# A change to a kernel

A Trainium2 kernel in raw Bass. Each change is traced through the code before it is run; then its result is given, and at the end why.

## The inputs

From the reference program:

~~~python
D_MODEL = 1024
BATCH = 1
SEQ = 1024
DEPTH = 1
CHUNK = 64
Q_BLOCK = 128
EPS = 1e-6
N_BRANCHES = 4
BRANCH_WIDTH = D_MODEL // 4
HEADS = 4
HEAD_DIM = BRANCH_WIDTH // HEADS
D_FF = 4 * D_MODEL
DN_DK = HEAD_DIM
DN_DV = HEAD_DIM
CONV_K = 4
MLA_NOPE = HEAD_DIM
MLA_ROPE = HEAD_DIM // 2
MLA_V = HEAD_DIM
MLA_Q_LORA = D_MODEL // 4
MLA_KV_LORA = D_MODEL // 8
ROPE_THETA = 10000.0
GLA_DK = HEAD_DIM // 2
GLA_DV = HEAD_DIM
GLA_RANK = 16
GLA_TAU = 16.0
FOX_DH = HEAD_DIM
IN_SIZES = (
    HEADS * (2 * DN_DK + DN_DV), HEADS * DN_DV, HEADS, HEADS,
    MLA_Q_LORA, MLA_KV_LORA, MLA_ROPE,
    HEADS * GLA_DK, HEADS * GLA_DK, HEADS * GLA_DV, HEADS * GLA_DV, GLA_RANK,
    HEADS * FOX_DH, HEADS * FOX_DH, HEADS * FOX_DH, HEADS,
)
IN_WIDTH = sum(IN_SIZES)
CTX_LEN = 256
GRID_W = 64
N_MIXERS = 4
BRANCH_W = D_MODEL // 2
MIX_W = N_MIXERS * BRANCH_W
HEAD_DIM_2 = 64
N_HEADS_A = BRANCH_W // HEAD_DIM_2
A_CONV = 4
RG_C = 8.0
B_CONV = 3
C_CONV = 31
N_IN_SLOTS = 11
def setup_inputs(seed=0):
    out = dict(first_inputs(seed))
    for name, value in second_inputs(seed + 1).items():
        if name != "x":
            out[name + "_2"] = value
    return out
def setup_inputs(seed=0):
    import zlib
    import numpy as np
    out = dict(_drawn_inputs(seed))
    spreads = {}
    factors = {'mla_q_norm': 5.526,
     'mla_kv_norm': 3.896,
     'ctx_2': 46.04,
     'mod_b_2': 3.359,
     'norm_g_2': 4.476,
     'a_br_2': 59.477,
     'a_bi_2': 42.465,
     'c_ln_g_2': 174.918,
     'c_ln_b_2': 200.0,
     'c_pw_b_2': 200.0,
     'd_b_2': 37.552,
     'd_scale_2': 8.0,
     'gla_gate_bias': 5.248,
     'c_ctx_2': 8.0}
    for name, (base, spread) in spreads.items():
        noise = np.random.default_rng([zlib.crc32(name.encode()), seed]).standard_normal(out[name].shape)
        drawn = base * np.exp(spread * noise) if base else spread * noise
        out[name] = jnp.asarray(drawn.astype(out[name].dtype))
    for name, factor in factors.items():
        out[name] = (out[name] * factor).astype(out[name].dtype)
    return out
~~~

## The kernel

This version passes the check below. Parts that the changes do not touch are left out, as marked.

~~~python
from contextlib import ExitStack
import numpy as np
import concourse.bass as bass
from concourse import mybir
F32 = mybir.dt.float32
F32R = mybir.dt.float32r
ALU = mybir.AluOpType
ACT = mybir.ActivationFunctionType
AX_X = mybir.AxisListType.X
P = 128
S = 1024
D = 1024
KT = D // P
HALF = 512
NH = S // HALF
BLK = S // P
HEADS, DH = 4, 64
CH = 64
GDK = 32
ROPE = 32
CTX = 256
EPS = 1e-6
LN_EPS = 1e-5
GRID_W = 64
# ... lines 25 to 28 left out
        self.c, self.engine, self.sem, self.base = c, engine, c.steps[engine], c.base[engine]
        self.at, self.count, self.order, n = {}, {}, [], 0
# ... lines 31 to 43 left out
    def value(self, name, k=None, i=0):
        return i * self.n + (self.base + self.place(name, k))
# ... lines 46 to 48 left out
    def step(self, name):
        assert self.order[self.next] == name, (self.engine, self.order[self.next], name)
        self.next = (self.next + 1) % self.n
        return self.sem
    def end(self, iterations=1):
        assert self.next == 0, (self.engine, self.order[self.next])
        self.c.base[self.engine] = self.base + iterations * self.n
class Core:
    def __init__(self, nc, ctx):
        self.nc, self.ctx, self.used = nc, ctx, {}
        self.steps = {e: self.sem(f"{e}_steps") for e in ("pe", "act", "vec", "pool", "dma")}
        self.base = {e: 0 for e in (*self.steps, "gemm_act", "gemm_dve")}
        self.loaded = [self.sem(f"weights_loaded_{s}") for s in range(2)]
        self.high_ready = self.sem("high_part_ready")
        self.low_ready = self.sem("low_part_ready")
        self.unit_done = self.sem("unit_multiplied")
        self.act_done = self.sem("unit_evacuated_by_act")
        self.dve_done = self.sem("unit_evacuated_by_dve")
        self.units = 0
# ... lines 68 to 70 left out
        self.parts = self.sb("weights_parts", [P, 2, 2, WK * P], F32R)
        self.psum = ctx.enter_context(nc.psum_tensor("psum", [P, 8, HALF], F32))
        self.scratch_stored = self.sem("scratch_stored")
        self.stored = 0
# ... lines 75 to 78 left out
    def sem(self, name):
        return self.ctx.enter_context(self.nc.semaphore(name))
    def sb(self, name, shape, dtype=F32, ctx=None, side="left"):
        self.used[name] = self.used.get(name, 0) + 1
        if self.used[name] > 1:
            name = f"{name}_{self.used[name]}"
        return (ctx or self.ctx).enter_context(self.nc.sbuf_tensor(name, shape, dtype,
                                                                    side=side))
    def banks(self, first, n=2):
        return self.psum[:, first:first + n, :].rearrange("p b n -> p (b n)")
# ... lines 89 to 95 stand in the diff
    c.ahead = None
    if then:
        assert n_units % 2 == 0
        c.ahead = (then[0].tensor.name, then[1], then[2])
    w = (kt + extra_kt) * P
    u0, l0 = c.units, list(c.loads)
# ... lines 102 to 111 left out
    def units(eng, body):
        whole = n_units // unroll
# ... lines 114 to 122 left out
    with nc.Block() as block:
        @block.sync
        def _(sp):
            def load(u, s, turn, q, fresh, j):
                if not fresh:
                    sp.wait_ge(c.low_ready, u + (u0 - 1))
                if not (fresh and ready):
                    sp.dma_start(c.raw[:, s, 0:w], weights[u + first]).then_inc(c.loaded[s], 16)
                if "sp" in background:
                    background["sp"](sp, q, j)
# ... lines 133 to 160 left out
            def split(u, s, turn, fresh, w=w):
                act.wait_ge(c.loaded[s], 16 * turn + 16 * (l0[s] + 1))
                if not fresh:
                    act.wait_ge(c.unit_done, u + (u0 - 1))
                nc.scalar.copy(c.parts[:, s, 0, 0:w], c.raw[:, s, 0:w]).then_inc(c.high_ready, 1)
# ... lines 166 to 174 left out
            def split(u, s, turn, fresh, w=w):
                if pool_cuts:
                    return
                dve.wait_ge(c.high_ready, u + (u0 + 1))
                nc.vector.tensor_tensor(c.parts[:, s, 1, 0:w], c.raw[:, s, 0:w],
                                        c.parts[:, s, 0, 0:w].bitcast(F32),
                                        ALU.subtract).then_inc(c.low_ready, 1)
# ... lines 182 to 190 left out
            def _(pool):
                def low(u):
                    s, n = u % 2, w if u < n_units else then[2] * P
                    pool.wait_ge(c.high_ready, u + u0 + 1)
                    nc.gpsimd.tensor_tensor(c.parts[:, s, 1, 0:n], c.raw[:, s, 0:n],
                                            c.parts[:, s, 0, 0:n].bitcast(F32),
                                            ALU.subtract).then_inc(c.low_ready, 1)
                background["pool"](*((pool, low) if pool_cuts else (pool,)))
        @block.tensor
        def _(pe):
# ... lines 201 to 214 left out
            def unit(u, s, turn, q, fresh, j):
                pe.wait_ge(c.low_ready, u + (u0 + 1))
# ... lines 217 to 223 left out
                inner = background.get("pe_inner")
                moving = (lambda k, xp, h: rhs(k, xp, h, q)) if rhs_by_unit else rhs
                mm = product(2 * s, s, 0, kt, moving, inner and (lambda k: inner(pe, q, k)))
                if extra_kt:
                    mm = product(4 + 2 * s, s, kt, extra_kt,
                                 lambda k, xp, h: extra_rhs(k, xp, h, q))
# ... lines 230 to 236 stand in the diff
        self.nc, self.c, self.t = nc, c, t
        self.weights = t["w_gate"][:, :, 0:D]
        self.out = c.sb("early_gate", [P, 2, HALF], ctx=ctx)
        self.half_done = c.sem("early_gate_half_multiplied")
        self.copied = c.sem("early_gate_half_copied")
        self.stored = [c.sem(f"early_gate_half_stored_{h}") for h in range(NH)]
        self.first, self.halves = 0, 0
    def then(self):
        return self.weights, self.first, KT
    def begin(self, n, hidden, bank, then=None):
        c = self.c
        self.ready = c.ahead is not None
        assert not self.ready or c.ahead == (self.weights.tensor.name, self.first, KT)
        assert n % 2 == 0
        self.n, self.hidden, self.bank, self.following = n, hidden, bank, then
        c.ahead = then and (then[0].tensor.name, then[1], then[2])
        self.u0, self.l0, self.f0, self.h0 = c.units, list(c.loads), self.first, self.halves
# ... lines 254 to 302 left out
        def high(u, w=D):
            s = u % 2
            act.wait_ge(c.loaded[s], 16 * (u // 2 + self.l0[s] + 1))
            if u >= 2:
                act.wait_ge(c.unit_done, self.u0 + u - 1)
            nc.scalar.copy(c.parts[:, s, 0, 0:w], c.raw[:, s, 0:w]).then_inc(c.high_ready, 1)
# ... lines 309 to 333 left out
        def low(u, w=D):
            s = u % 2
            dve.wait_ge(c.high_ready, self.u0 + u + 1)
            nc.vector.tensor_tensor(c.parts[:, s, 1, 0:w], c.raw[:, s, 0:w],
                                    c.parts[:, s, 0, 0:w].bitcast(F32),
                                    ALU.subtract).then_inc(c.low_ready, 1)
# ... lines 340 to 372 left out
    def end(self):
        assert self.planned == PORTIONS * self.n, self.planned
        for name, (program, at) in self.programs.items():
            assert at is None, (name, at)
        assert len(self.programs) == 4
# ... lines 378 to 393 left out
def vec(c, name, k=0, n=1):
# ... lines 395 to 403 left out
def store(c, eng, dram, tile):
    c.stored += 16
    eng.dma_start(dram, tile).then_inc(c.scratch_stored, 16)
# ... lines 407 to 419 left out
    dma, vecs = Steps(c, "dma", [("load", 64)]), Steps(c, "vec", [("eps", 2)])
# ... lines 421 to 423 left out
        def _(sp):
            for n, (dst, src) in enumerate((
                (c.ident, t["squares"][0]), (c.ones, t["squares"][1]),
                (c.head_ones, t["squares"][2]), (c.vectors, t["vectors"]),
            )):
                sp.dma_start(dst[:], src).then_inc(dma.sem, 16)
            sp.wait_ge(dma.sem, 64)
        @block.vector
        def _(dve):
            for n, value in enumerate((EPS, LN_EPS)):
                nc.vector.memset(c.eps[:, n:n + 1], value).then_inc(vecs.step("eps"), 1)
        @block.scalar
        def _(act):
            act.wait_ge(dma.sem, 64)
            nc.scalar.activation(c.silu[:], vec(c, "c_2", 0, 16), ACT.Silu).then_inc(
                silu.step("silu"), 1)
# ... lines 440 to 449 left out
        half = BLK // NH
        act = Steps(c, "act", [("square", half), "root", ("square_1", half), "root_1",
                               ("high", KT * NH)])
        vecs = Steps(c, "vec", ["rstd", ("scaled", half), "rstd_1", ("scaled_1", half),
                                ("low", KT * NH)])
        pes = Steps(c, "pe", [("turned", KT * NH)])
        loaded = [c.sem(f"x_blocks_loaded_{n}") for n in range(4)]
# ... lines 457 to 459 left out
        c.ahead = (t["w_in"].tensor.name, 0, KT)
        with nc.Block() as block:
            @block.sync
            def _(sp):
                for n in range(4):
                    sp.dma_start(x[:, 2 * n:2 * n + 2, :],
                                 xb[:, 2 * n:2 * n + 2, :]).then_inc(loaded[n], 16)
                for s in range(2):
                    sp.dma_start(c.raw[:, s, 0:w], t["w_in"][s]).then_inc(c.loaded[s], 16)
# ... lines 469 to 508 left out
                    v.wait_ge(act.sem, act.value("high", g))
# ... lines 510 to 525 left out
                        p.wait_ge(vecs.sem, vecs.value("low", g - 4))
# ... lines 527 to 532 left out
def project(nc, c, weights, first, n_units, hidden, out, then=None, act_epilogue=None,
            **options):
    def evacuate(act, u, s, result, act_count, dve_count, q, j):
        nc.scalar.copy(out[:, bass.ds(u, 1), :].rearrange("p a n -> p (a n)"),
                       result).then_inc(c.act_done, 1)
    gemm(nc, c, weights, n_units, KT, lambda k, part, h: hidden[:, k, part, h * HALF:(h + 1) * HALF],
         act_per_unit=1, act_epilogue=act_epilogue or evacuate, first=first, then=then, **options)
MOD_LOADS = 8
class Modulation:
    def __init__(self, c, t, ctx):
        self.c, self.t = c, t
        self.w = c.sb("mod_weights", [P, 2, 3 * D], ctx=ctx)
        self.loaded = [c.sem(f"mod_weights_loaded_{s}") for s in range(2)]
        self.multiplied = c.sem("mod_load_multiplied")
# ... lines 547 to 549 left out
    def load_others(self, pool):
        w, loaded = self.w, self.loaded
        with pool.Fori(1, MOD_LOADS // 2) as j:
            for q in range(2):
                pool.wait_ge(self.multiplied, 2 * j + (q - 1))
                pool.dma_start(w[:, q, :], self.t["mod_w"][2 * j + q]).then_inc(loaded[q], 16)
    def multiply(self, pe, q, j):
        c = self.c
        pe.wait_ge(self.loaded[q], 16 * j + 16)
# ... lines 559 to 566 left out
def modulate(nc, c, times, plus, gate):
    with ExitStack() as ctx:
        mod = c.sb("mod_out", [P, 24, 2], ctx=ctx)
        vecs = Steps(c, "vec", ["mod", "scale", "times", "plus", "gate"])
        with nc.Block() as block:
            @block.vector
            def _(v):
# ... lines 574 to 579 left out
                v.wait_ge(vecs.sem, vecs.value("scale"))
                nc.vector.tensor_tensor(
                    times[:], mod[:, 8:16, :], bcast(vec(c, "norm_g_2", 0, 8), 2),
                    ALU.mult).then_inc(vecs.step("times"), 1)
# ... lines 584 to 592 stand in the diff
        rstd = c.sb("branch_rstd", [P, BLK * HEADS], ctx=ctx) if norm else None
        silu = c.sb("branch_silu", [P, 2, S], ctx=ctx) if norm else None
        act = Steps(c, "act", (["square", "root", "silu"] if norm else []) + [("unused", 0)])
        vecs = Steps(c, "vec", (["sums", "rstd", "scaled"] if norm else []) + [("out", 4)])
# ... lines 597 to 599 left out
        half, whole = e + portions // 2, e + portions
        with nc.Block() as block:
            @block.scalar
            def _(a):
                if norm:
                    nc.scalar.activation(sq[:], view, ACT.Square).then_inc(act.step("square"), 1)
# ... lines 606 to 609 left out
                    nc.scalar.activation(silu[:], gate, ACT.Silu).then_inc(act.step("silu"), 1)
                early.act(a, whole)
            @block.vector
            def _(v):
                early.dve(v, e)
                if norm:
                    v.wait_ge(act.sem, act.value("square"))
                    nc.vector.tensor_reduce(ss[:], sq[:], AX_X, ALU.add).then_inc(
# ... lines 618 to 624 left out
                for g in range(4):
                    t, h = g // 2, g % 2
                    cols = slice(h * HALF, (h + 1) * HALF)
# ... lines 628 to 632 left out
                    else:
                        nc.vector.tensor_copy(o[:, t, cols], c.psum[:, g, :]).then_inc(
# ... lines 635 to 637 left out
            def _(p):
# ... lines 639 to 641 left out
                for g in range(4):
                    t, h = g // 2, g % 2
                    for q in range(4):
                        mm = nc.tensor.transpose(c.psum[:, g, q * P:(q + 1) * P],
                                                 o_tok[:, 4 * h + q, t * P:(t + 1) * P], c.ident[:])
                    mm.then_inc(pes.step("turned"), 1)
# ... lines 648 to 658 stand in the diff
    pes = Steps(c, "pe", [("turned", 4)])
    vecs = Steps(c, "vec", [("kept", 4)])
    with nc.Block() as block:
# ... lines 662 to 671 left out
        def _(v):
            for g in range(4):
                v.wait_ge(pes.sem, pes.value("turned", g))
                nc.vector.tensor_copy(
                    dst[:, 2 * g:2 * g + 2, :].rearrange("p b n -> p (b n)"), c.psum[:, g, :]).then_inc(
                    vecs.step("kept"), 1)
# ... lines 678 to 681 left out
def delta_net(nc, c, t, hidden, small, modulated, early):
    with ExitStack() as ctx:
        proj = c.sb("dn_projected", [P, 8, S], ctx=ctx)
        o_tok = c.sb("dn_out_tokens", [P, BLK + 1, 256], ctx=ctx)
# ... lines 686 to 704 left out
        sq = c.sb("dn_squares", [P, 2, S], ctx=ctx)
# ... lines 706 to 711 left out
        vecs = Steps(c, "vec", ["zero", ("conv", 24), "relu", "soft", "g", "gc", "to_end",
                                (("rstd", "unit"), 4), ("g_tok", 2)])
# ... lines 714 to 720 left out
            def _(sp):
                sp.dma_start(restart[:], t["restart"].partition_broadcast(P)).then_inc(
                    c.steps["dma"], 16)
                early.sp(sp, g0 + 64)
            @block.gpsimd
            def _(pool):
                modulation.load_others(pool)
# ... lines 728 to 756 left out
                        a.wait_ge(vecs.sem, vecs.value("unit", n - 2))
# ... lines 758 to 857 left out
        def sb(name, *shape):
            return c.sb("dn_" + name, [P, *shape], ctx=ctx)
        masks = sb("masks", DN_MASKS, P)
        select = sb("row_selectors", 10, P)
        ks, qs, kb, kbe, kt, vb = (sb(n, 2, P) for n in
                                   ("k", "q", "k_beta", "k_beta_decay", "k_tail", "v_beta"))
# ... lines 864 to 885 left out
        vecs = Steps(c, "vec", ["k_beta", "v_beta", "q_decay", "k_tail", "k_beta_decay", "ends",
                                "diff", "upper", "lower", "a_turned", "a", "a_level0",
                                "inverse0", "a_level0t", "turned0", "qk_even", "qk_odd"]
                     + sum([[f"inverse{n}", f"turned{n}"] + carried["vec"][n]
                            for n in levels[:-1]], [])
                     + [f"turned{LEVELS - 1}", "w", "u"])
# ... lines 892 to 949 left out
            def _(sp):
                sp.dma_start(masks[:], t["dn_masks"]).then_inc(c.steps["dma"], 16)
                sp.dma_start(select[:], t["selectors"]).then_inc(c.steps["dma"], 16)
                early.sp(sp, e + PORTIONS * BLK)
                sp.wait_ge(c.steps["dma"], d0 + 32)
# ... lines 955 to 1168 left out
        vecs = Steps(c, "vec", ["v_new0", "fade0", "state_a0", "state_b0", "v_new1"])
# ... lines 1170 to 1197 left out
            def _(a):
                a.wait_ge(pes.sem, pes.value("add1"))
                nc.scalar.copy(o_tok[:, BLK, :], ps[:, 1, 256:512]).then_inc(act.step("out"), 1)
# ... lines 1201 to 1204 left out
        proj = c.sb("gla_projected", [P, 6, S], ctx=ctx)
        project(nc, c, t["w_in"], 13, 6, hidden, proj, early.then())
        early.begin(6, hidden, lambda half: 4, (t["w_in"], 19, KT))
        o_tok = c.sb("gla_out_tokens", [P, BLK, 256], ctx=ctx)
# ... lines 1209 to 1226 left out
        vecs = Steps(c, "vec", ["neg", "log", "sum", "to_end", "ends", "q_in", "k_in", "k_tail"])
# ... lines 1228 to 1234 left out
            def _(sp):
                sp.dma_start(restart[:], t["restart"].partition_broadcast(P)).then_inc(
                    c.steps["dma"], 16)
                sp.dma_start(gate_up[:], t["gla_gate_up"]).then_inc(c.steps["dma"], 16)
                early.sp(sp, e + 16)
# ... lines 1240 to 1252 left out
                a.wait_ge(pes.sem, pes.value("gate"))
# ... lines 1254 to 1309 left out
        def sb(name, *shape):
            return c.sb("gla_" + name, [P, *shape], ctx=ctx)
# ... lines 1312 to 1316 left out
        vecs = Steps(c, "vec", ["k", "tail", "attn", "tail_tok", "added0", "state0", "added1",
                                "state1"])
# ... lines 1319 to 1327 left out
            def _(sp):
                sp.dma_start(masks[:], t["gla_masks"]).then_inc(c.steps["dma"], 16)
                early.sp(sp, e + KT * BLK)
            @block.gpsimd
            def _(g):
                nc.gpsimd.memset(state[:], 0.0).then_inc(c.steps["pool"], 1)
# ... lines 1334 to 1418 left out
        o_tok = c.sb("mla_out_tokens", [P, BLK, 256], ctx=ctx)
        v_tok = c.sb("mla_value_tokens", [P, BLK, 256], ctx=ctx)
# ... lines 1421 to 1429 left out
def latent_inputs(nc, c, t, latent, small, q, k, v_tok, early):
    with ExitStack() as ctx:
        sq = c.sb("mla_squares", [P, 3, S], ctx=ctx)
# ... lines 1433 to 1440 left out
        vecs = Steps(c, "vec", ["pe_cos", "pe_sin", "pe", ("rstd", 2), ("unit", 3),
                                (("cos", "sin", "rot"), HEADS), ("v", 4)])
# ... lines 1443 to 1447 left out
        with nc.Block() as block:
            @block.sync
            def _(sp):
                for dst, src in ((rope[:], t["rope"]), (w_q[:], t["mla_w_q"]),
                                 (w_kv[:], t["mla_w_kv"])):
                    sp.dma_start(dst, src).then_inc(c.steps["dma"], 16)
                early.sp(sp, e + 32)
# ... lines 1455 to 1525 left out
            def _(p):
# ... lines 1527 to 1539 left out
                p.wait_ge(vecs.sem, vecs.value("unit"))
# ... lines 1541 to 1548 left out
                for h in range(HEADS):
                    if h >= 2:
                        p.wait_ge(act.sem, act.value("plain", h - 2))
# ... lines 1552 to 1561 left out
                p.wait_ge(act.sem, act.value("plain"))
                p.wait_ge(vecs.sem, vecs.value("sin"))
                for g in range(4):
                    for q2 in range(2):
                        b = 2 * g + q2
                        last = mm(c.psum[:, g, q2 * 256:(q2 + 1) * 256],
                                  latent[:, 2, b * P:(b + 1) * P], w_kv[:, 256:512], start=True,
                                  stop=True)
# ... lines 1570 to 1589 stand in the diff
        ones = c.sb("fox_ones", [P, S], ctx=ctx)
        total = c.sb("fox_forget_sum", [P, S], ctx=ctx)
        act = Steps(c, "act", ["abs", "exp", "ln", ("q", HEADS), ("k", HEADS), ("f_q", HEADS),
                               ("f_k", HEADS)])
        vecs = Steps(c, "vec", ["neg", "log", "sum"])
# ... lines 1595 to 1599 left out
            def _(sp):
                early.sp(sp, e + 32)
            @block.tensor
            def _(p):
                early.pe(p, e + 32)
# ... lines 1605 to 1661 left out
def attend(nc, c, t, which_mask, rows, q, k, v_tok, o_tok, early, portions):
    with ExitStack() as ctx:
# ... lines 1664 to 1685 left out
        vecs = Steps(c, "vec", vec_spec)
# ... lines 1687 to 1698 left out
        with nc.Block() as block:
            @block.sync
            def _(sp):
                sp.dma_start(mask[:], t["attention_masks"][:, which_mask, :]).then_inc(
                    c.steps["dma"], 16)
                early.sp(sp, e + portions)
# ... lines 1705 to 1760 left out
            def _(p):
# ... lines 1762 to 1773 left out
                for n in range(len(turns) + 1):
# ... lines 1775 to 1777 left out
                    if n <= last_turn:
                        p.wait_ge(act.sem, act.value(f"exp{n}"))
                        if n:
                            p.wait_ge(act.sem, act.value(f"low{n - 1}"))
                            if (n - 1) // 4 >= 4:
                                p.wait_ge(vecs.sem, vecs.value(f"high{n - 1}"))
# ... lines 1784 to 1788 left out
                    if n:
# ... lines 1790 to 1792 left out
                        if b >= 4:
                            p.wait_ge(vecs.sem, vecs.value(f"high{m}"))
                        if b and h == 0:
                            p.wait_ge(vecs.sem, vecs.value(f"out{b - 1}"))
                        for x in range(b + 1):
                            last = mm(c.psum[:, 6, 64 * h:64 * h + 64],
                                      turned[:, m % 2, x * P:(x + 1) * P],
                                      v_tok[:, x, 64 * h:64 * h + 64], start=(x == 0),
                                      stop=(x == b))
                        last.then_inc(pes.step(f"values{m}"), 1)
# ... lines 1803 to 1850 stand in the diff
            to = gate[:, q, :] if q else out
            nc.vector.tensor_tensor(to, gate[:, q, :], result,
                                    ALU.mult).then_inc(c.dve_done, 1 if q else 2)
            if q:
                dve.wait_ge(c.dve_done, dve_count(u))
                nc.vector.tensor_tensor(out, out, gate[:, q, :], ALU.add).then_inc(c.dve_done, 1)
        d0 = c.base["gemm_dve"]
# ... lines 1858 to 1864 stand in the diff
    act, vecs = Steps(c, "act", [("high", n)]), Steps(c, "vec", [("low", n)])
    with nc.Block() as block:
        if meanwhile:
            @block.sync
            def _(sp):
                meanwhile(sp)
        @block.scalar
        def _(a):
            for k in range(n):
                if wait:
                    wait(c, a, k)
                nc.scalar.copy(dst[:, k, 0, :], src[:, k, :]).then_inc(act.step("high"), 1)
        @block.vector
        def _(v):
            for k in range(n):
                if wait:
                    wait(c, v, k)
                v.wait_ge(act.sem, act.value("high", k))
                nc.vector.tensor_tensor(dst[:, k, 1, :], src[:, k, :],
                                        dst[:, k, 0, :].bitcast(F32), ALU.subtract).then_inc(
# ... lines 1885 to 1890 stand in the diff
    def square(act, u, s, result, act_count, dve_count, q, j):
        if not isinstance(u, int) or u >= 2:
            act.wait_ge(c.dve_done, dve_count(u - 2, 1))
        act.wait_ge(c.dve_done, dve_count(u, 0))
        nc.scalar.activation(sq[:, s, :], one(y, u), ACT.Square).then_inc(c.act_done, 1)
    def keep(dve, u, s, result, act_count, dve_count, q, j):
# ... lines 1897 to 1903 left out
        nc.vector.tensor_tensor(total[:], total[:], sq[:, s, :], ALU.add).then_inc(c.dve_done, 1)
    return dict(act_per_unit=1, act_epilogue=square, dve_per_unit=2, dve_epilogue=keep,
                banks_read_by="dve", background=clearing(nc, c, total[:]))
def clearing(nc, c, tile):
    vecs = Steps(c, "vec", ["zero"])
    vecs.end()
    def clear(dve, q, j):
        if isinstance(j, int) and j == 0 and q == 0:
            nc.vector.memset(tile, 0.0).then_inc(vecs.step("zero"), 1)
            dve.wait_ge(vecs.sem, vecs.value("zero"))
    return {"dve": clear}
def add_residual(nc, c, t, y, total, factor, x_tokens, x_dram, keep_dram, out=None, times=None,
                 plus=None, defer=False, loaded=None):
    with ExitStack() as ctx:
        x = loaded if loaded is not None else c.sb("residual_in", [P, KT, S], ctx=ctx)
        sq = c.sb("residual_squares", [P, 2, S], ctx=ctx)
# ... lines 1920 to 1933 left out
        vecs = Steps(c, "vec", ["rstd1"] + adds + ([] if defer else ["rstd2"]) + tail)
        turns = KT if x_tokens is not None else 0
        order = sum([([f"turned{k}"] if k < turns else []) + ([f"sum2{k - 3}"] if k > 2 else [])
                     for k in range(KT + 3)], [])
# ... lines 1938 to 1996 left out
                    v.wait_ge(act.sem, act.value("high", k))
# ... lines 1998 to 2014 left out
                    v.wait_ge(act.sem, act.value("high", k))
# ... lines 2016 to 2061 left out
def load_residual(c, sp, x, source, tokens):
    for n in range(2):
        c.residuals[n] += 16
        at = slice(n * HALF, (n + 1) * HALF) if tokens else slice(n * KT // 2, (n + 1) * KT // 2)
        to, src = (x[:, :, at], source[:, :, at]) if tokens else (x[:, at, :], source[:, at, :])
        sp.dma_start(to, src).then_inc(c.residual_loaded[n], 16)
# ... lines 2068 to 2071 left out
def mlp(nc, c, t, h, y, total, sq):
    rstd = total[:]
    with ExitStack() as ctx:
        u_parts = c.sb("mlp_hidden", [P, KT, 2, S], F32R, ctx=ctx)
        def relu(dve, u, s, result, act_count, dve_count, q, j):
# ... lines 2077 to 2081 left out
            nc.vector.tensor_tensor(low, sq[:, s, :], high.bitcast(F32),
                                    ALU.subtract).then_inc(c.dve_done, 1)
        def square(act, u, s, result, act_count, dve_count, q, j):
            act.wait_ge(c.dve_done, dve_count(u))
            nc.scalar.activation(sq[:, s, :], sq[:, s, :], ACT.Square).then_inc(c.act_done, 1)
            act.wait_ge(c.act_done, act_count(u))
            nc.scalar.copy(u_parts[:, bass.ds(u, 1), 0, :].rearrange("p a n -> p (a n)"),
                           sq[:, s, :]).then_inc(c.act_done, 1)
        def add(dve, u, s, result, act_count, dve_count, q, j):
            nc.vector.tensor_tensor(one(y, u), one(y, u), result, ALU.add).then_inc(c.dve_done, 1)
        def copy(dve, u, s, result, act_count, dve_count, q, j):
            nc.vector.tensor_copy(one(y, u), result).then_inc(c.dve_done, 1)
        vecs = Steps(c, "vec", ["rstd"])
# ... lines 2095 to 2098 left out
        for chunk in range(FF_CHUNKS):
            gemm(nc, c, t["w_mlp_in"], KT, KT, lambda k, x, n: h[:, k, x, n * HALF:(n + 1) * HALF],
                 act_per_unit=2, act_epilogue=square, dve_per_unit=2, dve_epilogue=relu,
                 banks_read_by="dve", first=KT * chunk, then=(t["w_mlp_out"], KT * chunk, KT),
                 background=None if chunk else {"dve": invert})
            if chunk == 0:
                vecs.end()
            if chunk < FF_CHUNKS - 1:
                how = dict(dve_per_unit=1, dve_epilogue=add if chunk else copy, banks_read_by="dve")
            else:
                how = sum_squares(nc, c, y, sq, total, True)
            gemm(nc, c, t["w_mlp_out"], KT, KT,
# ... lines 2111 to 2117 stand in the diff
        with ExitStack() as inner:
            small = c.sb("small_projections", [P, 2, S], ctx=inner)
            early = EarlyGates(nc, c, t, inner)
            project(nc, c, t["w_in"], 0, 2, hidden, small, (t["w_in"], 2, KT))
# ... lines 2122 to 2147 stand in the diff
def context_values(nc, c, t, times, plus, v_ctx):
    with ExitStack() as ctx:
        x = c.sb("ctx_tokens", [P, 2, D], ctx=ctx)
# ... lines 2151 to 2154 left out
        plain = c.sb("ctx_plain", [P, 2, CTX], ctx=ctx)
        parts = c.sb("ctx_parts", [P, KT, 2, CTX], F32R, ctx=ctx)
        act = Steps(c, "act", [("square", 2), "root", (("plain", "high"), KT)])
        vecs = Steps(c, "vec", ["rstd", ("scaled", 2), ("low", KT)])
# ... lines 2159 to 2163 left out
            def _(sp):
                sp.dma_start(x[:], t["ctx"].rearrange("(b p) d -> p b d", p=P)).then_inc(
                    c.steps["dma"], 16)
# ... lines 2167 to 2180 left out
                        a.wait_ge(vecs.sem, vecs.value("low", k - 2))
# ... lines 2182 to 2184 left out
                    a.wait_ge(act.sem, act.value("plain", k))
# ... lines 2186 to 2197 left out
                    v.wait_ge(act.sem, act.value("high", k))
# ... lines 2199 to 2206 left out
                        p.wait_ge(act.sem, act.value("plain", k - 4))
# ... lines 2208 to 2220 left out
        def sb(name, *shape):
            return c.sb("lru_" + name, [P, *shape], ctx=ctx)
# ... lines 2223 to 2236 left out
        before = dict(zip(groups[1:], groups))
# ... lines 2238 to 2256 left out
        act, vecs = Steps(c, "act", a_spec), Steps(c, "vec", v_spec)
# ... lines 2258 to 2476 left out
TAPS = 31
def two_convolutions(nc, c, t, h, y):
    half = TAPS // 2
    order = [half] + [k for k in range(TAPS) if k != half]
# ... lines 2481 to 2485 left out
        vecs = Steps(c, "vec", [("tap", 24), ("last", TAPS - 25), "left", "right"])
# ... lines 2487 to 2489 left out
        b, x, val, gate = (z[:, n, :] for n in range(4))
# ... lines 2491 to 2533 left out
        stored = c.sem("gated_conv_stored")
# ... lines 2535 to 2544 left out
                pool.wait_ge(vecs.sem, vecs.value("right", i=j))
# ... lines 2546 to 2562 left out
    u, gate = y[:, MIX:2 * MIX, :], y[:, 0:MIX, :]
    with ExitStack() as ctx:
        parts = c.sb("glu_parts", [P, MIX, 2, S], F32R, ctx=ctx)
        sq, stat = tiles[:, 0:MIX, :], tiles[:, MIX, :]
        act = Steps(c, "act", [("square", MIX), "root"])
        vecs = Steps(c, "vec", [("centred", MIX), "rstd", ("normed", MIX)])
# ... lines 2569 to 2614 left out
        act, vecs = Steps(c, "act", [("silu", MIX), ("high", MIX)]), Steps(c, "vec", [("low", MIX)])
# ... lines 2616 to 2624 left out
        def low(v, q, j):
            if q == 2:
                for m in range(MIX):
                    v.wait_ge(act.sem, act.value("high", m))
                    nc.vector.tensor_tensor(parts[:, m, 1, :], u[:, m, :],
                                            parts[:, m, 0, :].bitcast(F32),
                                            ALU.subtract).then_inc(vecs.step("low"), 1)
# ... lines 2632 to 2643 left out
            def _(sp):
                load_residual(c, sp, x, t["cat"][0:KT].rearrange("n p s -> p n s"), False)
# ... lines 2646 to 2746 left out
    def copy(dve, u, s, result, act_count, dve_count, q, j):
        nc.vector.tensor_copy(one(y, u), result).then_inc(c.dve_done, 1)
# ... lines 2749 to 2766 left out
                def _(pe):
                    pooling.product(pe, MIX - 1)
                @block.vector
                def _(v):
                    pooling.finish(v, MIX - 1)
# ... lines 2772 to 2780 left out
            def _(sp):
                sp.dma_start(glu, glu_dram).then_inc(loaded, 16)
# ... lines 2783 to 2807 left out
def final_norm(nc, c, t, y, x, total):
    with ExitStack() as ctx:
# ... lines 2810 to 2818 left out
        with nc.Block() as block:
# ... lines 2820 to 2862 left out
            def _(sp):
                for b in range(BLK):
                    sp.wait_ge((vecs if b % 2 else act).sem, rows_done(b))
                    store(c, sp, t["out"][b * P:(b + 1) * P, :], y[:, b, :])
                sp.wait_ge(c.scratch_stored, c.stored)
        for s in (pes, vecs, act):
            s.end()
def build(nc, t):
    with ExitStack() as ctx:
        c = Core(nc, ctx)
        scratch = {"branch": [4, P, 2, S], "x_mid": [P, KT, S], "x_second": [P, KT, S],
                   "cat": [4 * MIX, P, S], "gate": [32, P, S]}
# ... lines 2875 to 2892 stand in the diff
                                 times=lambda k: vec(c, "norm_mlp_pre", k), defer=True, loaded=x)
                    x_ctx.close()
                    mlp(nc, c, t, h, y, total, sq)
                h = c.sb("mixer_in", [P, KT, 2, S], F32R, ctx=mix_ctx, side="right")
                add_residual(nc, c, t, y, total, lambda k: vec(c, "norm_mlp_post", k), None,
                             t["x_mid"], t["x_second"], out=h, times=lambda k: times[:, k, 0:1],
                             plus=lambda k: plus[:, k, 0:1])
# ... lines 2900 to 2904 left out
            with ExitStack() as tiles_ctx:
                tiles = c.sb("pool_projected", [P, 2 * MIX, S], ctx=tiles_ctx)
                x_ctx, final_ctx = ctx.enter_context(ExitStack()), ctx.enter_context(ExitStack())
                x = glu_conv_branch(nc, c, t, h, mix_ctx, y, tiles, x_ctx)
                final, total = mixer_out(nc, c, t, y, tiles, x, x_ctx, final_ctx, gate)
        final_norm(nc, c, t, y, final, total)
def unit_columns():
# ... lines 2912 to 2918 left out
    order = np.array([0, 2, 1, 3])
# ... lines 2920 to 3065 left out
~~~

## The check

Each version is built for the chip and then run in the instruction-level simulator with its race detector on. The run must end, and the outputs must be finite and agree with the reference within bounds. A version can fail by a data race, a semaphore race, a deadlock, NaN or inf, wrong values, a read of memory that it has not written, or a refusal by the build. The simulator fills memory that was never written with NaN and refuses most reads of bytes that still belong to an earlier tile.

## Change 1, to the kernel above

~~~diff
--- before.py
+++ after.py
@@ -89,7 +89,7 @@
 def gemm(nc, c, weights, n_units, kt, rhs, act_per_unit=0, act_epilogue=None,
          dve_per_unit=0, dve_epilogue=None, banks_read_by="act", first=0, unroll=2,
          extra_kt=0, extra_rhs=None, halves=NH, cols=HALF, then=None, background=None, pool_cuts=False,
-         banks_free=None, rhs_by_unit=False):
+         banks_free=None, rhs_by_unit=False, lead=None, lead_order=None):
     background = background or {}
     ready = c.ahead is not None
     assert not ready or c.ahead == (weights.tensor.name, first, kt + extra_kt), c.ahead
@@ -230,7 +230,34 @@
                 mm.then_inc(c.unit_done, 1)
                 if "pe" in background:
                     background["pe"](pe, q, j)
-            units(pe, unit)
+            def first_two():
+                pe.wait_ge(c.low_ready, u0 + 2)
+                ks = lead_order or list(range(kt))
+                for k in ks:
+                    lead(pe, k)
+                    for u in range(2):
+                        n = 0
+                        for wp, xp in ((0, 0), (0, 1), (1, 0)):
+                            for h in range(halves):
+                                mm = nc.tensor.matmul(c.psum[:, 2 * u + h, 0:cols],
+                                                      c.parts[:, u, wp, k * P:(k + 1) * P],
+                                                      rhs(k, xp, h),
+                                                      start=(k == ks[0] and n < halves),
+                                                      stop=(k == ks[-1] and n >= 2 * halves))
+                                n += 1
+                        if k == ks[-1]:
+                            mm.then_inc(c.unit_done, 1)
+                if "pe" in background:
+                    for u in range(2):
+                        background["pe"](pe, u, 0)
+            def each(u, s, turn, q, fresh, j):
+                if lead and fresh:
+                    if q == 0:
+                        first_two()
+                else:
+                    unit(u, s, turn, q, fresh, j)
+            assert not lead or (ready and not extra_kt)
+            units(pe, each)
 PORTIONS = 2 * KT
 class EarlyGates:
     def __init__(self, nc, c, t, ctx):
@@ -584,9 +611,10 @@
                 nc.vector.tensor_copy(plus[:], mod[:, 0:8, :]).then_inc(vecs.step("plus"), 1)
                 nc.vector.tensor_copy(gate[:], mod[:, 16:24, 0]).then_inc(vecs.step("gate"), 1)
         vecs.end()
-def tokens_to_channels(nc, c, o_tok, out_dram, early, portions, gate=None, gain=None, norm=False):
+def tokens_to_channels(nc, c, o_tok, out_dram, early, portions, gate=None, gain=None, norm=False,
+                       out=None, meanwhile=None):
     with ExitStack() as ctx:
-        o = c.sb("branch_channels", [P, 2, S], ctx=ctx)
+        o = out if out is not None else c.sb("branch_channels", [P, 2, S], ctx=ctx)
         sq = c.sb("branch_squares", [P, BLK * HEADS, DH], ctx=ctx) if norm else None
         ss = c.sb("branch_square_sums", [P, BLK * HEADS], ctx=ctx) if norm else None
         root = c.sb("branch_rms", [P, BLK * HEADS], ctx=ctx) if norm else None
@@ -648,11 +676,15 @@
                 early.pe(p, whole)
             @block.sync
             def _(sp):
+                if meanwhile:
+                    meanwhile(sp)
                 early.sp(sp, half)
-                sp.wait_ge(vecs.sem, vecs.value("out"))
-                store(c, sp, out_dram, o[:])
+                if out is None:
+                    sp.wait_ge(vecs.sem, vecs.value("out"))
+                    store(c, sp, out_dram, o[:])
                 early.sp(sp, whole)
-                sp.wait_ge(c.scratch_stored, c.stored)
+                if out is None:
+                    sp.wait_ge(c.scratch_stored, c.stored)
         for s in (act, vecs, pes):
             s.end()
 def channels_to_tokens(nc, c, src, dst):
@@ -1570,20 +1602,27 @@
                     last.then_inc(pes.step("v"), 1)
         for s in (act, vecs, pes):
             s.end()
-def forgetting_attention(nc, c, t, hidden, small, early):
+def forgetting_attention(nc, c, t, hidden, small, early, plain, x):
     with ExitStack() as ctx:
         o_tok = c.sb("fox_out_tokens", [P, BLK, 256], ctx=ctx)
-        v_tok = c.sb("fox_value_tokens", [P, BLK, 256], ctx=ctx)
-        q, k = (c.sb(n, [P, HEADS, S], ctx=ctx) for n in ("fox_q", "fox_k"))
-        with ExitStack() as inner:
-            proj = c.sb("fox_projected", [P, 6, S], ctx=inner)
-            project(nc, c, t["w_in"], 19, 6, hidden, proj, early.then())
-            early.begin(6, hidden, lambda half: 7, (t["w_gate"][:, :, D:], 0, 2))
-            channels_to_tokens(nc, c, proj[:, 4:6, :], v_tok)
-            forgetting_inputs(nc, c, proj, small, q, k, early)
-        attend(nc, c, t, 1, 97, q, k, v_tok, o_tok, early, 48)
-        tokens_to_channels(nc, c, o_tok, t["branch"][3], early, 16)
+        with ExitStack() as middle:
+            v_tok = c.sb("fox_value_tokens", [P, BLK, 256], ctx=middle)
+            q, k = (c.sb(n, [P, HEADS, S], ctx=middle) for n in ("fox_q", "fox_k"))
+            with ExitStack() as inner:
+                proj = c.sb("fox_projected", [P, 6, S], ctx=inner)
+                project(nc, c, t["w_in"], 19, 6, hidden, proj, early.then())
+                early.begin(6, hidden, lambda half: 7, (t["w_gate"][:, :, D:], 0, 2))
+                channels_to_tokens(nc, c, proj[:, 4:6, :], v_tok)
+                forgetting_inputs(nc, c, proj, small, q, k, early)
+            attend(nc, c, t, 1, 97, q, k, v_tok, o_tok, early, 48)
+        plain_tile, loaded = plain()
+        def load(sp):
+            for i in range(3):
+                sp.dma_start(plain_tile[:, i], t["branch"][i]).then_inc(loaded[i], 16)
+            load_residual(c, sp, x(), t["x"].rearrange("(b p) d -> p b d", p=P), True)
+        tokens_to_channels(nc, c, o_tok, None, early, 16, out=plain_tile[:, 3], meanwhile=load)
         early.end()
+        return plain_tile, loaded
 def forgetting_inputs(nc, c, proj, small, q, k, early):
     with ExitStack() as ctx:
         soft = c.sb("fox_softplus", [P, S], ctx=ctx)
@@ -1803,48 +1842,44 @@
                 early.pe(p, e + portions)
         for s in (act, vecs, pes):
             s.end()
-def gate_and_merge(nc, c, t, hidden, merged_ctx):
+def gate_and_merge(nc, c, t, plain, branch_loaded, early):
     with ExitStack() as ctx:
         o = c.sb("branches", [P, 8, 2, S], F32R, ctx=ctx)
-        with ExitStack() as inner:
-            plain = c.sb("branch_plain", [P, 4, 2, S], ctx=inner)
-            act, vecs = Steps(c, "act", [("high", 4)]), Steps(c, "vec", [("low", 4)])
-            loaded = [c.sem(f"branch_loaded_{i}") for i in range(4)]
-            with nc.Block() as block:
-                @block.sync
-                def _(sp):
-                    for i in range(4):
-                        sp.dma_start(plain[:, i], t["branch"][i]).then_inc(loaded[i], 16)
-                @block.scalar
-                def _(a):
-                    for i in range(4):
-                        a.wait_ge(loaded[i], 16)
-                        nc.scalar.copy(o[:, 2 * i:2 * i + 2, 0, :],
-                                       plain[:, i]).then_inc(act.step("high"), 1)
-                @block.vector
-                def _(v):
-                    for i in range(4):
-                        v.wait_ge(act.sem, act.value("high", i))
-                        nc.vector.tensor_tensor(o[:, 2 * i:2 * i + 2, 1, :], plain[:, i],
-                                                o[:, 2 * i:2 * i + 2, 0, :].bitcast(F32),
-                                                ALU.subtract).then_inc(vecs.step("low"), 1)
-            act.end()
-            vecs.end()
-        merged = c.sb("merged", [P, KT, S], ctx=merged_ctx, side="right")
+        merged = plain[:].rearrange("p i t s -> p (i t) s")
         gate = c.sb("gate", [P, 4, S], ctx=ctx)
         start = VECTORS["b_gate"][0]
         loaded = [c.sem(f"gate_loaded_{q}") for q in range(4)]
+        act = Steps(c, "act", [("high", 4)])
+        vecs = Steps(c, "vec", [("low", 4)])
         def load_gates(pool):
+            for h in range(NH):
+                pool.wait_ge(early.stored[h], 16 * 32)
             for j in range(KT):
                 for q in range(4):
                     if j:
                         pool.wait_ge(c.dve_done, d0 + 8 * (j - 1) + 2 * q + (2 if q else 1))
                     pool.dma_start(gate[:, q, :], t["gate"][4 * j + q]).then_inc(loaded[q], 16)
-        def sigmoid(act, q, j):
-            act.wait_ge(loaded[q], 16 * j + 16)
+        def sigmoid(a, q, j):
+            if isinstance(j, int) and j == 0 and q == 0:
+                for i in range(4):
+                    if i < 3:
+                        a.wait_ge(branch_loaded[i], 16)
+                    nc.scalar.copy(o[:, 2 * i:2 * i + 2, 0, :], plain[:, i]).then_inc(
+                        act.step("high"), 1)
+            a.wait_ge(loaded[q], 16 * j + 16)
             nc.scalar.activation(gate[:, q, :], gate[:, q, :], ACT.Sigmoid,
                                  bias=c.vectors[:, bass.ds(4 * j + (start + q), 1)]).then_inc(
                                      c.act_done, 1)
+        def low(v, q, j):
+            if isinstance(j, int) and j == 0 and q == 0:
+                for i in range(4):
+                    v.wait_ge(act.sem, act.value("high", i))
+                    nc.vector.tensor_tensor(o[:, 2 * i:2 * i + 2, 1, :], plain[:, i],
+                                            o[:, 2 * i:2 * i + 2, 0, :].bitcast(F32),
+                                            ALU.subtract).then_inc(vecs.step("low"), 1)
+        def branch_ready(pe, q, k):
+            if k == 0:
+                pe.wait_ge(vecs.sem, vecs.value("low", q))
         def add(dve, u, s, result, act_count, dve_count, q, j):
             dve.wait_ge(c.act_done, act_count(u))
             out = merged[:, bass.ds(j, 1), :].rearrange("p a n -> p (a n)")
@@ -1858,7 +1893,10 @@
         gemm(nc, c, t["w_gate"][:, :, D:], 32, 2,
              lambda k, x, h, i: o[:, 2 * i + k, x, h * HALF:(h + 1) * HALF], rhs_by_unit=True,
              act_per_unit=1, dve_per_unit=2, dve_epilogue=add, banks_read_by="dve", unroll=4,
-             then=(t["w_out"], 0, KT), background={"act": sigmoid, "pool": load_gates})
+             then=(t["w_out"], 0, KT),
+             background={"act": sigmoid, "dve": low, "pe_inner": branch_ready, "pool": load_gates})
+        act.end()
+        vecs.end()
         return merged
 def split(nc, c, src, dst, wait=None, meanwhile=None):
     n = src.shape[1]
@@ -1885,6 +1923,34 @@
                                             vecs.step("low"), 1)
     act.end()
     vecs.end()
+class Splitting:
+    def __init__(self, nc, c, tiles, dst, order=None, wait=None):
+        self.nc, self.c, self.tiles, self.dst, self.wait = nc, c, tiles, dst, wait
+        self.order = order or list(range(len(tiles)))
+        self.act = Steps(c, "act", [f"high{k}" for k in self.order])
+        self.vecs = Steps(c, "vec", [f"low{k}" for k in self.order])
+        self.act.end()
+        self.vecs.end()
+    def high(self, a, k):
+        if self.wait:
+            self.wait(a, k)
+        self.nc.scalar.copy(self.dst[:, k, 0, :], self.tiles[k]).then_inc(
+            self.act.step(f"high{k}"), 1)
+    def low(self, v, k):
+        v.wait_ge(self.act.sem, self.act.value(f"high{k}"))
+        self.nc.vector.tensor_tensor(self.dst[:, k, 1, :], self.tiles[k],
+                                     self.dst[:, k, 0, :].bitcast(F32),
+                                     ALU.subtract).then_inc(self.vecs.step(f"low{k}"), 1)
+    def on_act(self, a, q, j):
+        if isinstance(j, int) and j == 0 and q == 0:
+            for k in self.order:
+                self.high(a, k)
+    def on_dve(self, v, q, j):
+        if isinstance(j, int) and j == 0 and q == 0:
+            for k in self.order:
+                self.low(v, k)
+    def ready(self, pe, k):
+        pe.wait_ge(self.vecs.sem, self.vecs.value(f"low{k}"))
 def one(tile, u):
     return tile[:, bass.ds(u, 1), :].rearrange("p a n -> p (a n)")
 def sum_squares(nc, c, y, sq, total, add):
@@ -2111,7 +2177,7 @@
                  lambda k, x, n: u_parts[:, k, x, n * HALF:(n + 1) * HALF], first=KT * chunk,
                  then=(t["w_mlp_in"], KT * (chunk + 1), KT) if chunk < FF_CHUNKS - 1
                  else (t["w_in_2"], 0, KT), **how)
-def branches(nc, c, t, merged_ctx, modulated):
+def branches(nc, c, t, x_ctx, merged_ctx, modulated):
     with ExitStack() as ctx:
         hidden = c.sb("hidden", [P, KT, 2, S], F32R, ctx=ctx)
         norm_input(nc, c, t, hidden)
@@ -2122,26 +2188,29 @@
             delta_net(nc, c, t, hidden, small, modulated, early)
             latent_attention(nc, c, t, hidden, small, early)
             gated_linear(nc, c, t, hidden, small, early)
-            forgetting_attention(nc, c, t, hidden, small, early)
-            with nc.Block() as block:
-                @block.sync
-                def _(sp):
-                    for h in range(NH):
-                        sp.wait_ge(early.stored[h], 16 * 32)
-        return gate_and_merge(nc, c, t, hidden, merged_ctx)
-def mix_out(nc, c, t, merged, merged_ctx, y, total, sq, x_ctx):
+            kept = {}
+            def residual():
+                return kept["x"]
+            def plain():
+                kept["x"] = c.sb("mlp_residual", [P, KT, S], ctx=x_ctx, side="right")
+                tile = c.sb("branch_plain", [P, 4, 2, S], ctx=merged_ctx, side="right")
+                return tile, [c.sem(f"branch_loaded_{i}") for i in range(3)]
+            plain, loaded = forgetting_attention(nc, c, t, hidden, small, early, plain, residual)
+    merged = gate_and_merge(nc, c, t, plain, loaded, early)
+    return merged, kept["x"]
+def mix_out(nc, c, t, merged, merged_ctx, y, total, sq):
     with ExitStack() as ctx:
         parts = c.sb("merged_parts", [P, KT, 2, S], F32R, ctx=ctx)
-        split(nc, c, merged, parts)
+        splitting = Splitting(nc, c, [merged[:, k, :] for k in range(KT)], parts)
+        how = sum_squares(nc, c, y, sq, total, False)
+        clear = how["background"]["dve"]
+        def on_dve(v, q, j):
+            splitting.on_dve(v, q, j)
+            clear(v, q, j)
+        how["background"] = {"act": splitting.on_act, "dve": on_dve}
+        gemm(nc, c, t["w_out"], KT, KT, lambda k, x, n: parts[:, k, x, n * HALF:(n + 1) * HALF],
+             then=(t["w_mlp_in"], 0, KT), lead=splitting.ready, **how)
         merged_ctx.close()
-        x = c.sb("mlp_residual", [P, KT, S], ctx=x_ctx, side="right")
-        with nc.Block() as block:
-            @block.sync
-            def _(sp):
-                load_residual(c, sp, x, t["x"].rearrange("(b p) d -> p b d", p=P), True)
-        gemm(nc, c, t["w_out"], KT, KT, lambda k, x, n: parts[:, k, x, n * HALF:(n + 1) * HALF],
-             then=(t["w_mlp_in"], 0, KT), **sum_squares(nc, c, y, sq, total, False))
-    return x
 PAD = 3
 EXT = S + PAD + CTX
 MIX = 4
@@ -2875,18 +2944,18 @@
         for name, shape in scratch.items():
             t[name] = nc.dram_tensor(f"{name}_scratch", shape, F32, kind="Internal").ap()
         load_constants(nc, c, t)
+        x_ctx = ctx.enter_context(ExitStack())
         merged_ctx = ctx.enter_context(ExitStack())
         times, plus = c.sb("mod_times", [P, KT, 2]), c.sb("mod_plus", [P, KT, 2])
         gate = c.sb("mod_gate", [P, KT])
-        merged = branches(nc, c, t, merged_ctx, (times, plus, gate))
+        merged, x = branches(nc, c, t, x_ctx, merged_ctx, (times, plus, gate))
         y = c.sb("y", [P, KT, S])
         with ExitStack() as mix_ctx:
             with ExitStack() as sums_ctx:
                 total = c.sb("square_totals", [P, S], ctx=sums_ctx)
                 sq = c.sb("squares", [P, 2, S], ctx=sums_ctx)
                 with ExitStack() as mlp_ctx:
-                    x_ctx = ctx.enter_context(ExitStack())
-                    x = mix_out(nc, c, t, merged, merged_ctx, y, total, sq, x_ctx)
+                    mix_out(nc, c, t, merged, merged_ctx, y, total, sq)
                     h = c.sb("mlp_in", [P, KT, 2, S], F32R, ctx=mlp_ctx)
                     add_residual(nc, c, t, y, total, lambda k: vec(c, "norm_mix_post", k),
                                  True, None, t["x_mid"], out=h,
~~~

### Trace

1. Hunks in order.
- `gemm` gains `lead` and `lead_order`. `first_two` multiplies units 0 and 1 k by k into banks `2 * u + h` (0 to 3), waiting `low_ready` and incrementing `unit_done`.
- `tokens_to_channels` gains `out` and `meanwhile`; with `out` it drops the store and two sync waits.
- `forgetting_attention` closes `middle` early, obtains `plain_tile` and x, and loads three branches plus the residual.
- `gate_and_merge` aliases `merged` onto `plain`; the high/low cuts move into the gemm as background, and `load_gates` takes over the `early.stored` waits.
- `Splitting` is new. `branches` loses its sync block. `mix_out` uses `Splitting` with `lead`. `build` enters `x_ctx` first.

2. `first_two` arithmetic. `pe.wait_ge(c.low_ready, u0 + 2)` covers both weight slots. The assert demands `ready`, and the gate gemm passes `then=(t["w_out"], 0, KT)`, so `c.ahead` matches. At k=0, n runs 0 to 5 per unit; `start` holds for n=0,1 (h=0,1), once per bank; `stop` holds at k=7 for n=4,5. Unit 0 uses banks 0 and 1, unit 1 banks 2 and 3, so does one start destroy another group's sum? The Trainium skill's PSUM page states that `first_mm` clears only the bank it writes, and each bank has one group. At k=7 unit 0 increments `unit_done` before unit 1 does, as matmuls complete in program order. `each` skips q=1 when fresh, so the count stays one per unit. Closed.

3. `Splitting` counters. Both Steps objects call `end()` at construction with `next == 0`. For vec base b, `low0`..`low7` occupy b+1..b+8. `sum_squares` builds `zero` afterwards at b+9. `on_dve` runs the splitting first and then `clear`, so the increments arrive in that order. PE at k=0 waits b+1, at k=3 b+4, at k=7 b+8. The matching act values are waited by each low. The counts agree.

4. Can the background cuts deadlock? In `mix_out`, PE waits on a DVE low, which waits on an ACT high, which waits on nothing. Trouble needs ACT or DVE to wait on unit 0 before the background call. The call positions on those engines are left out. On DVE, `clear` must run before `keep` adds into `total` at unit 0, so the background there precedes the epilogue. A split that is not fresh waits `unit_done` of u-2, so unit 2's split is the first that could wait on unit 0. The printed lines show no cycle.

5. `gate_and_merge` counters. `act` ("high", 4) and `vecs` ("low", 4) start at the current bases and end after the gemm; the gemm itself counts on `act_done` and `dve_done`. `load_gates` uses `d0` from `gemm_dve`, which `low` does not increment. Unit q waits `low` q at k=0 through `pe_inner`; in the j=1 and j=7 trips that constant is already met. `product`'s position for the inner call is left out; nothing printed puts it after the matmuls.

6. Sources of `plain`. Entries 0 to 2 arrive by DMA and ACT waits `branch_loaded[i]` ≥ 16, one semaphore per transfer. Their DRAM source was stored in earlier calls, each of which waits `scratch_stored`. Entry 3 is written by DVE copies in `tokens_to_channels`, with no wait in `sigmoid`. Is it visible to ACT? It lies in an earlier Block. Printed passing code relies on Block exit in the same manner: `channels_to_tokens` ends on DVE copies nobody waits for, and old `split` fed PE that way. Those are engine writes, not DMAs, so the removed `out` wait served only the store.

7. `merged` over `plain`. The add at j=0 writes `merged[:, 0]`, the bytes of `plain[:, 0]`, first half. Could that overtake the cuts? DVE issues all four lows at j=0, q=0, each after its ACT high; unit 0's matmul waits low 0 and the add depends on unit 0's result. For j=2 the target is `plain[:, 1]`, whose low 1 was awaited by unit 1. At j=7 the target is the second half of `plain[:, 3]`, long read. The overwrite is ordered.

8. The removed sync block waited `early.stored[h]` ≥ 512 before the `early_gate` tile was freed and before gate loads. Now the tile is released with stores possibly in flight, so who writes those bytes next? Left stack: `hidden` 64 KiB, `small` 8 KiB, `early_gate` 4 KiB, so early_gate lies at offset 72 to 76 KiB from hidden's start. After release `o` takes 0 to 64 KiB and `gate` 64 to 80 KiB. ACT and DVE writes to `o` miss it. `gate` is first written by the pool DMAs, which follow `pool.wait_ge(early.stored[h], 16 * 32)` for both halves. The same waits order the DRAM `gate` scratch reads. Hidden's last PE readers end at the Block exit. Closed by the pool waits.

9. Right-side tiles. x (32 KiB) is allocated first, then `plain` (32 KiB); `merged_ctx` closes before `x_ctx`, last in, first out. They are taken after `middle` closes, so their bytes may have held q, k or attention tiles, whose engine users are finished at Block exit.

10. Space in `mix_out`: parts 64, y 32, total 4, sq 8, x 32, merged 32 = 172 KiB beside the constants. The unchanged `mlp` holds h 64, u_parts 64, y 32, total 4, sq 8 = 172 KiB beside the same constants. The peaks are equal. Gate stage: 64+16+64 = 144. Last branch stage: hidden 64, small 8, early 4, o_tok 8, plus 64 = 148.

11. Residual x. `load_residual` is still the first call, so `c.residuals` counts are unchanged, and `add_residual` still takes `loaded=x`. Names: `plain` in `branches` is a function passed before being rebound; `x()` runs after `plain()` filled `kept`. The operands are legal: ACT and DVE on SBUF, F32R parts for PE as before. `merged` is a rearranged view indexed by `bass.ds`, within 8 rows.

12. Weighing. No certain fault appears. The riskiest new access is the gate load over `early_gate` after the sync block left, and the pool waits of 512 close it. Residual doubt rests on the unseen places where the gemm calls its background and inner hooks. The forecast is a pass.

Verdict before the run: it passes the check (chance of passing: 79 in 100).

### Result

The version passed the check.

## Why change 1 passed

A near version failed with a data race:

~~~text
RaceCondition: Single-core race (core 0)
WRITE(gate) without proper synchronization with prior op READ(early_gate) that updates early_gate_half_stored_0 to 512, but this WRITE only waited on early_gate_half_stored_0 >= 496. Both are SDMA packets (numbered per (queue, engine) ring, over the whole run, in the order their producers registered them): prior is packets on HWDGE queue of SP (qSPDynamicHW) engines 0,1,2,3,4,5,6,7,8,9,10,11,12,13,14,15 (#148 on engine 0); current is packets on SWDGE queue 0 (qPoolDynamic) engines 0,1,2,3,4,5,6,7,8,9,10,11,12,13,14,15 (#10 on engine 0): different DMA queues, and nothing but a waited semaphore  [cut]
[cut]
~~~

From that version to this one:

~~~diff
--- before.py
+++ after.py
@@ -1853,8 +1853,8 @@
         vecs = Steps(c, "vec", [("low", 4)])
         def load_gates(pool):
+            for h in range(NH):
+                pool.wait_ge(early.stored[h], 16 * 32)
             for j in range(KT):
                 for q in range(4):
-                    for h in range(NH):
-                        pool.wait_ge(early.stored[h], 16 * (4 * j + q + 1))
                     if j:
                         pool.wait_ge(c.dve_done, d0 + 8 * (j - 1) + 2 * q + (2 if q else 1))
~~~

The place most easily broken is the reuse of `early_gate`'s bytes. The change deletes the sync block that waited `early.stored[h], 16 * 32`, then lets `gate_and_merge` allocate `gate` after `early_gate` has been released. Stores issued from SP may then still be reading `early_gate` while Pool's DMAs write `gate`.

What keeps it right is the loop at the head of `load_gates`: `pool.wait_ge(early.stored[h], 16 * 32)` for both halves, before any `pool.dma_start(gate[:, q, :], ...)`. 16 * 32 = 512, the full count of each half's stores.

The near version waited `16 * (4 * j + q + 1)` before each load. That covers the DRAM slot being read, but the whole count is reached only at j = 7, q = 3. The message names a write to `gate` that had waited only for 496 (16 * 31, one store short of the full count; it does not say which load this was), against the read of `early_gate` that takes the semaphore to 512. It says the two are on different DMA queues and only a waited semaphore orders them.

The deciding rule, that overlapping DMAs on different DMA queues need a waited semaphore, here at its full count, is in the message and on the Trainium skill's DMA page.

On a chip. No chip run of this version is shown, and a pass in the simulator leaves that open.

The trace in hindsight. Step 8 decided it: it asked who next writes the bytes of `early_gate` and closed on the two Pool waits of 512; the `gate` write and the `early_gate` read are the pair that the near run reports. Its exact offsets rest on allocator behaviour that is not printed, but the message confirms that `gate` meets `early_gate`.



Steps 4 and 5 rest on left-out hook positions; the pass settles them for the simulator.

To carry over. When a change removes a wait for outstanding DMA stores and lets a new tile take their source bytes, check that the tile's first DMA write waits for the full store count of every semaphore, not just the count for the slot it reads.
